# A change to a kernel

A Trainium2 kernel in Tile for eight cores. Each change is traced through the code before it is run; then its result is given, and at the end why.

## The inputs

From the reference program:

~~~python
D_MODEL = 1024
BATCH = 1
SEQ = 512
DEPTH = 1
DEC_BATCH = 1
DEC_SEQ = 1024
PAST_LEN = 128
HEAD_DIM = 64
H_A = 8
N_GROUPS_B = 3
HG_B = 4
H_B = N_GROUPS_B * HG_B
WINDOWS_B = (128, 512, 2048)
DILATIONS_B = (1, 4, 16)
BLK = 64
GRID_W = 64
WIN_ROWS = 8
WIN_COLS = 16
NUM_BUCKETS = 32
T5_MAX_DIST = 1024
D_FF = 4 * D_MODEL
EPS = 1e-6
NEG = -1e30
QA_W = H_A * HEAD_DIM
QB_W = H_B * HEAD_DIM
IN_W = 3 * QA_W + 3 * QB_W + 2 * D_MODEL
kernel_name = "hybrid_natten_dilated_encoder"
_drawn_inputs = setup_float32
def setup_float32(seed: int = 0) -> dict:
    key = jax.random.key(0)
    ks = jax.random.split(key, 16)
    f32 = jnp.float32
    def nrm(k, shape, scale):
        return jax.random.normal(k, shape, f32) * scale
    return {
        "x_prompt": nrm(ks[0], (BATCH, SEQ, D_MODEL), 1.0),
        "x_sample": nrm(ks[1], (DEC_BATCH, DEC_SEQ, D_MODEL), 1.0),
        "norm_mix": 1.0 + nrm(ks[2], (DEPTH, D_MODEL), 0.02),
        "w_in": nrm(ks[3], (DEPTH, D_MODEL, IN_W), D_MODEL ** -0.5),
        "q_norm_a": 1.0 + nrm(ks[4], (DEPTH, HEAD_DIM), 0.02),
        "k_norm_a": 1.0 + nrm(ks[5], (DEPTH, HEAD_DIM), 0.02),
        "q_norm_b": 1.0 + nrm(ks[6], (DEPTH, HEAD_DIM), 0.02),
        "k_norm_b": 1.0 + nrm(ks[7], (DEPTH, HEAD_DIM), 0.02),
        "rpb_a": nrm(ks[8], (DEPTH, H_A, 2 * WIN_ROWS - 1, 2 * WIN_COLS - 1), 0.1),
        "t5_bias": nrm(ks[9], (NUM_BUCKETS, H_B), 0.1),
        "w_branch_a": nrm(ks[10], (DEPTH, QA_W, D_MODEL), QA_W ** -0.5),
        "w_branch_b": nrm(ks[11], (DEPTH, HG_B * HEAD_DIM, D_MODEL), (HG_B * HEAD_DIM) ** -0.5),
        "w_out": nrm(ks[12], (DEPTH, D_MODEL, D_MODEL), D_MODEL ** -0.5),
        "norm_mlp": 1.0 + nrm(ks[13], (DEPTH, D_MODEL), 0.02),
        "w_up": nrm(ks[14], (DEPTH, D_MODEL, D_FF), D_MODEL ** -0.5),
        "w_down": nrm(ks[15], (DEPTH, D_FF, D_MODEL), D_FF ** -0.5),
    }
def setup_float32(seed=0):
    import zlib
    import numpy as np
    out = dict(_drawn_inputs(seed))
    spreads = {}
    factors = {'norm_mix': 8.0,
     'q_norm_a': 8.0,
     'k_norm_a': 8.0,
     'q_norm_b': 8.0,
     'k_norm_b': 8.0,
     'rpb_a': 6.992,
     't5_bias': 8.0,
     'norm_mlp': 8.609}
    for name, (base, spread) in spreads.items():
        noise = np.random.default_rng([zlib.crc32(name.encode()), seed]).standard_normal(out[name].shape)
        drawn = base * np.exp(spread * noise) if base else spread * noise
        out[name] = __import__('jax').numpy.asarray(drawn.astype(out[name].dtype))
    for name, factor in factors.items():
        out[name] = (out[name] * factor).astype(out[name].dtype)
    return out
def setup_inputs():
    return {k: jnp.asarray(v).astype(jnp.bfloat16) for k, v in setup_float32(0).items()}
~~~

## The kernel

This version passes the check below.

~~~python
from contextlib import ExitStack
import ml_dtypes
import numpy as np
import concourse.tile as tile
from concourse import bass, mybir
ACT = mybir.ActivationFunctionType
ALU = mybir.AluOpType
AX = mybir.AxisListType
F32 = mybir.dt.float32
BF = mybir.dt.bfloat16
F16 = mybir.dt.float16
EPS = 1e-6
NEG = -1e30
GROUPS = [list(range(8))]
NB = 6
SEQ_OF = [0, 0, 1, 1, 1, 1]
SEQ_BLOCKS = [[0, 1], [2, 3, 4, 5]]
Q1, Q2, K1, K2, Q0, QA, K0, KA, VA, V0, V1, V2 = [64 * i for i in range(12)]
SLOT_Q0, SLOT_QA = 4, 5
def input_shard_spec():
    return {"rpb_a": (None, ("core_a", "core_b", "hbm"), None, None)}
def _buckets(rel):
    half = 16
    ret = np.where(rel > 0, half, 0)
    n = np.abs(rel)
    max_exact = half // 2
    large = max_exact + (
        np.log(np.maximum(n, 1) / max_exact) / np.log(1024 / max_exact) * (half - max_exact)
    ).astype(np.int32)
    large = np.minimum(large, half - 1)
    return (ret + np.where(n < max_exact, n, large)).astype(np.int32)
def _t5_select(par):
    idx = np.arange(320)
    rel_own = 2 * (idx - 159)
    rel_oth = rel_own + 1 - 2 * par
    rel1 = 2 * (np.arange(512) - 255)
    rel2 = 2 * (np.arange(1024) - 511)
    cols = []
    for rel, dil in ((rel_own, 1), (rel_oth, 1), (rel1, 4), (rel2, 16)):
        valid = (rel % dil == 0) & (np.abs(rel) <= 64 * dil)
        m = np.zeros((33, len(rel)), np.float32)
        b = _buckets(rel)
        for j in range(len(rel)):
            m[b[j] if valid[j] else 32, j] = 1.0
        cols.append(m)
    return np.concatenate(cols, axis=1)
def _rpb_select(par):
    m = np.zeros((31, 192), np.float32)
    for role, k in enumerate((0, 1 - 2 * par, 2 * par - 1)):
        for i in range(64):
            dc = 2 * (i - 32) + k
            if abs(dc) <= 15:
                m[dc + 15, role * 64 + i] = 1.0
    return m
def _col_mask(par):
    m = np.zeros((128, 2, 2, 32), np.float32)
    a = np.arange(32)
    for qt in range(2):
        c = 2 * a + (par if qt == 0 else 1 - par)
        cs = np.clip(c - 8, 0, 48)
        for kt in range(2):
            kc = 2 * a + (par if kt == 0 else 1 - par)
            ok = (kc[None, :] >= cs[:, None]) & (kc[None, :] < cs[:, None] + 16)
            m[:, qt, kt, :] = np.tile(np.where(ok, 0.0, -NEG), (4, 1))
    return m
def _row_mask():
    m = np.zeros((128, 12), np.float32)
    for r in range(4):
        for rr in range(12):
            d = rr - 4 - r
            m[32 * r : 32 * r + 32, rr] = 0.0 if -4 <= d <= 3 else -NEG
    return m
def _flip_blocks():
    m = np.zeros((128, 128), np.float32)
    for r in range(4):
        for i in range(32):
            m[32 * r + 31 - i, 32 * r + i] = 1.0
    return m
def _bf(a):
    return np.ascontiguousarray(a).astype(ml_dtypes.bfloat16)
def kernel(tc, ins, outs):
    nc = tc.nc
    es = ExitStack()
    with es:
        _body(tc, nc, ins, outs, es)
def _body(tc, nc, ins, outs, es):
    xin = [ins["x_prompt"][0], ins["x_sample"][0]]
    w_in = ins["w_in"][0]
    eye = np.eye(128, dtype=np.float32)
    cst_c = nc.inline_tensor(_bf(np.stack([eye, -eye[::-1], -_flip_blocks()], axis=1)), name="c_mats")
    sel = np.zeros((2, 33, 2368), np.float32)
    for par in range(2):
        sel[par, :, 0:2176] = _t5_select(par)
        sel[par, 0:31, 2176:] = _rpb_select(par)
    sel_c = nc.inline_tensor(_bf(sel), name="c_sel")
    msk = np.stack(
        [np.concatenate([_col_mask(p).reshape(128, 128), _row_mask()], axis=1) for p in range(2)]
    ).astype(np.float32)
    msk_c = nc.inline_tensor(msk, name="c_msk")
    def ids(eng):
        pid = eng.snap(eng.partition_id())
        par = eng.snap(pid % 2)
        return pid, par
    pid_s, par_s = ids(nc.sync)
    oth_s = nc.sync.snap(1 - par_s)
    slot_s = nc.sync.snap(pid_s // 2)
    pid_a = nc.scalar.snap(nc.scalar.partition_id())
    slot_a = nc.scalar.snap(pid_a // 2)
    par_a = nc.scalar.snap(pid_a % 2)
    pid_g, par_g = ids(nc.gpsimd)
    slot_g = nc.gpsimd.snap(pid_g // 2)
    oth_g = nc.gpsimd.snap(1 - par_g)
    nc.scalar.preload_act_table_set("natural_log_exp_and_others")
    es.enter_context(nc.allow_non_contiguous_dma(reason="small strided parameter loads"))
    P = es.enter_context(tc.sbuf_pool(name="persist", bufs=1))
    W3 = es.enter_context(tc.sbuf_pool(name="small", bufs=3))
    M = es.enter_context(tc.sbuf_pool(name="main", bufs=1))
    PS = es.enter_context(tc.psum_pool(name="psum", bufs=1))
    class Ring:
        def __init__(self, *banks):
            self.banks, self.n = banks, 0
        def tile(self, shape, dtype, name):
            bank = self.banks[self.n % len(self.banks)]
            self.n += 1
            return PS.tile(shape, dtype, name=f"{name}{bank}", offset=2048 * bank)
    ps_mm, ps_s, ps_t, ps_v = Ring(0, 1, 2), Ring(3, 4), Ring(5, 6), Ring(7)
    SIZE = {F32: 4, BF: 2, F16: 2}
    class Region:
        def __init__(self, at, end):
            self.at, self.end = at, end
        def tile(self, shape, dtype, name):
            n = int(np.prod(shape[1:])) * SIZE[dtype]
            n = (n + 31) // 32 * 32
            t = M.tile(shape, dtype, name=name, offset=self.at)
            self.at += n
            assert self.at <= self.end, (name, self.at, self.end)
            return t
    K = 1024
    WAT = 164 * K
    mats = P.tile([128, 3, 128], BF, name="mats")
    identb, flip, flipb = mats[:, 0, :], mats[:, 1, :], mats[:, 2, :]
    identh = P.tile([128, 128], F16, name="identh")
    onesb = P.tile([128, 128], BF, name="onesb")
    nc.vector.memset(onesb[:], 1.0)
    gm_bf = P.tile([128, 2, 8], BF, name="gm_bf")
    gm = P.tile([128, 2, 8], F32, name="gm")
    gmix, gmlp = gm[:, 0, :], gm[:, 1, :]
    gq_bf = P.tile([128, 4], BF, name="gq_bf")
    gqk = P.tile([128, 2], F32, name="gqk")
    xT = P.tile([128, 8, 192], BF, name="xT")
    sig = P.tile([128, 16, 192], F16, name="sig")
    RA = P.tile([128, 4, 192], BF, name="RA")
    RB = P.tile([128, 4, 96], BF, name="RB")
    SAB = P.tile([128, 8, 192], BF, name="SAB")
    SA = SAB[0:64, :, :]
    SB = P.tile([128, 8, 96], BF, name="SB")
    R = Region(0, 36 * K)
    xg_ = {g0: R.tile([128, 2, 2, 1024], BF, f"xr{g0}") for g0 in (0, 2, 4)}
    Wq = R.tile([128, 8, 768], BF, "Wq")
    R = Region(36 * K, 60 * K)
    hT = [R.tile([128, 8, 512], F16, f"hT{i}") for i in range(3)]
    R = Region(WAT, WAT + 24 * K)
    t5sel = R.tile([33, 2368], BF, "t5sel")
    fsb = R.tile([1, 2176], BF, "fsb")
    msk_t = R.tile([128, 140], F32, "msk_t")
    rsb = R.tile([15, 192], BF, "rsb")
    rpbT = R.tile([31, 15], BF, "rpbT")
    t5s = R.tile([33, 3], BF, "t5s")
    nc.vector.memset(t5s[:], NEG)
    TT = R.tile([128, 1728], BF, "TT")
    FT = R.tile([128, 3, 12, 32], BF, "FT")
    zp = R.tile([96, 256], F32, "zp")
    zs = R.tile([96, 192], F32, "zs")
    R = Region(60 * K, 92 * K)
    wgate = [R.tile([128, 8, 512], BF, f"wgate{c}") for c in range(4)]
    R = Region(92 * K, WAT)
    QA_ = R.tile([128, 1536], F16, "QAz")
    QB = R.tile([128, 3, 768], F16, "QBz")
    KT = R.tile([128, 2, 1536], F16, "KT")
    VT = R.tile([128, 12, 256], F16, "VT")
    TAF = R.tile([128, 2, 3, 2, 4, 32], BF, "TAF")
    TAI = R.tile([128, 2, 3, 2, 4, 32], BF, "TAI")
    TB = R.tile([128, 1728], BF, "TB")
    S_t = [R.tile([128, 1280], F32, f"S{i}") for i in range(2)]
    P_t = [R.tile([128, 1344], F16, f"Pt{i}") for i in range(3)]
    PT_t = [R.tile([128, 8, 128], F16, f"PT{i}") for i in range(3)]
    sq_t = [R.tile([128, 512], F32, f"sq{i}") for i in range(3)]
    qn_t = [R.tile([128, 512], F16, f"qn{i}") for i in range(2)]
    PH_t = {r0: [R.tile([128, 2, 128], F16, f"PH{r0}_{i}") for i in range(1)] for r0 in (0, 96)}
    o_t = [R.tile([128, 128], F16, f"o{i}") for i in range(3)]
    for t in qn_t:
        nc.vector.memset(t[:], 0.0)
    nc.vector.memset(QA_[0:64, :], 0.0)
    nc.vector.memset(QB[64:128, 0:2, :], 0.0)
    nc.vector.memset(QB[0:64, 2, :], 0.0)
    xo_ = R.tile([96, 2, 1024], BF, "xo")
    xo = [xo_[:, e, :] for e in range(2)]
    xs = R.tile([96, 1024], F16, "xs")
    hTo = R.tile([128, 8, 192], F16, "hTo")
    R = Region(WAT, WAT + 24 * K)
    wa = R.tile([128, 4, 1024], BF, "wa")
    wb = R.tile([128, 2, 4, 1024], BF, "wb")
    rot = {}
    def nxt(lst):
        i = rot.get(id(lst), 0)
        rot[id(lst)] = i + 1
        return lst[i % len(lst)]
    wv = w_in.rearrange("(k p) c -> p k c", p=128)
    def load_x(g0, eng, par, oth):
        s = SEQ_OF[g0]
        b = g0 - SEQ_BLOCKS[s][0]
        view = xin[s].rearrange("(b i two) d -> two i b d", two=2, i=128)
        for o in range(2):
            eng.dma_start(
                out=xg_[g0][:, o, :, :],
                in_=view[bass.ds(par if o == 0 else oth, 1), :, b : b + 2, :].rearrange("o i b d -> (o i) b d"),
            )
    def wload(eng, off, base, idx):
        eng.dma_start(out=Wq[:, :, off : off + 64], in_=wv[:, :, bass.ds(idx * 64 + base, 64)])
    nc.sync.dma_start(out=mats[:], in_=cst_c[:, :, :])
    load_x(0, nc.sync, par_s, oth_s)
    for s, (lo, n) in enumerate(((0, 32), (32, 64))):
        view = xin[s].rearrange("(j p two) d -> j p (two d)", two=2, p=n)
        nc.scalar.dma_start(
            out=xo_[lo : lo + n, :, :].rearrange("p e d -> p (e d)"),
            in_=view[bass.ds(pid_a, 1), :, :].rearrange("j p d -> (j p) d"),
        )
    nc.scalar.dma_start(out=gm_bf[:, 0, :], in_=ins["norm_mix"][0].rearrange("(k p) -> p k", p=128))
    nc.scalar.dma_start(
        out=t5s[0:32, :],
        in_=ins["t5_bias"].rearrange("b (g s) -> s b g", g=3)[bass.ds(slot_a, 1), :, :].rearrange("o b g -> (o b) g"),
    )
    nc.scalar.dma_start(out=t5sel[:], in_=sel_c[bass.ds(par_a, 1), :, :].rearrange("o a b -> (o a) b"))
    for off, base in ((Q0, 1536), (K0, 2304), (V0, 3072), (Q1, 1536 + 256), (Q2, 1536 + 512), (K1, 2304 + 256),
                      (K2, 2304 + 512), (V1, 3072 + 256), (V2, 3072 + 512)):
        wload(nc.sync, off, base, slot_s)
    load_x(2, nc.sync, par_s, oth_s)
    colm = msk_t[:, 0:128].rearrange("p (a b) -> p a b", b=32)
    rowm = msk_t[:, 128:140]
    nc.vector.tensor_copy(gm[:, 0, :], gm_bf[:, 0, :])
    nc.vector.tensor_copy(identh[:], identb)
    msx = P.tile([128, 12], F32, name="msx")
    epsx = P.tile([128, 12], F32, name="epsx")
    rx = P.tile([128, 12], F32, name="rx")
    eps_t = P.tile([128, 1], F32, name="eps_t")
    nc.vector.memset(eps_t[:], EPS)
    def after(inst, prior, reason):
        tc.add_manual_dep(
            inst.ins, prior.ins.name,
            mybir.DependencyInfo(mybir.DependencyClass.Sync, mybir.DependencyReason.DATA),
            reason=reason,
        )
    def warm(n):
        pt = ps_v.tile([128, 512], F32, name="warm_ps")
        for _ in range(n):
            nc.tensor.matmul(
                pt[:], lhsT=onesb[:], rhs=onesb[:].unsqueeze(1).to_broadcast([128, 4, 128]), start=True, stop=True
            )
    def do_group(g0, prior=None):
        i0 = g0 // 2
        for kk in range(4):
            pt = ps_s.tile([128, 2, 512], BF, name="s_ps")
            for k2 in range(2):
                k = 2 * kk + k2
                for j in range(4):
                    tr = nc.tensor.transpose(
                        pt[:, k2, j * 128 : j * 128 + 128],
                        xg_[g0][:, j % 2, j // 2, k * 128 : k * 128 + 128],
                        identb,
                    )
                    if prior is not None and kk == 0:
                        after(tr, prior, "x arrives later")
            nc.scalar.activation(hT[i0][:, 2 * kk, :], pt[:, 0, :], ACT.Copy, scale=gmix[:, 2 * kk : 2 * kk + 1])
            nc.vector.tensor_scalar(
                hT[i0][:, 2 * kk + 1, :], pt[:, 1, :], gmix[:, 2 * kk + 1 : 2 * kk + 2], None, ALU.mult
            )
    def do_qkv(g, o, prior=None):
        t = 2 * g + o
        pos = t * 128
        h = hT[g // 2]
        hp = (t % 4) * 128
        ph = ps_mm.tile([128, 512], F32, name="mm_ps")
        if o == 0:
            pv = ps_mm.tile([128, 512], F32, name="mm_ps")
            for k in range(8):
                lhs = h[:, k, hp : hp + 128]
                mm = nc.tensor.matmul(ph[:], lhsT=lhs, rhs=Wq[:, k, 0:512], start=(k == 0), stop=(k == 7))
                if k == 0 and prior is not None:
                    after(mm, prior, "statistics first")
                mm = nc.tensor.matmul(pv[:, 0:256], lhsT=lhs, rhs=Wq[:, k, 512:768], start=(k == 0), stop=(k == 7))
            h0, nh, vsrc = 0, 8, pv[:, 0:256]
            heads = ph[:]
        else:
            for k in range(8):
                mm = nc.tensor.matmul(
                    ph[:, 0:320], lhsT=h[:, k, hp : hp + 128], rhs=Wq[:, k, 320:640], start=(k == 0), stop=(k == 7)
                )
                if k == 0 and prior is not None:
                    after(mm, prior, "weights arrive later")
            h0, nh, vsrc = 5, 3, ph[:, 192:320]
            heads = ph[:, 0:192]
        n = nh * 64
        sq = nxt(sq_t)
        nc.scalar.activation(sq[:, 0:n], heads, ACT.Square)
        ss = W3.tile([128, 8], F32, name="ss")
        nc.vector.tensor_reduce(
            ss[:, 0:nh], sq[:, 0:n].rearrange("p (h c) -> p h c", c=64), axis=AX.X, op=ALU.add
        )
        lq = W3.tile([128, 8], F32, name="lq")
        rq = W3.tile([128, 8], F32, name="rq")
        nc.scalar.activation(lq[:, 0:nh], ss[:, 0:nh], ACT.Ln, scale=1.0 / 64.0, bias=epsx[:, t : t + 1])
        nc.scalar.activation(rq[:, 0:nh], lq[:, 0:nh], ACT.Exp, scale=-0.5)
        nv = 256 if o == 0 else 128
        nc.scalar.activation(VT[:, t, 0:nv], vsrc, ACT.Copy, scale=rx[:, t : t + 1])
        qn = nxt(qn_t)
        nc.vector.tensor_tensor(
            qn[:, h0 * 64 : h0 * 64 + n].rearrange("p (h c) -> p h c", c=64),
            heads.rearrange("p (h c) -> p h c", c=64),
            rq[:, 0:nh].unsqueeze(2).to_broadcast([128, nh, 64]),
            op=ALU.mult,
        )
        pt = ps_t.tile([128, 4, 128], F16, name="t_ps")
        if o == 0:
            for i in range(4):
                nc.tensor.transpose(pt[:, i, :], qn[:, i * 128 : i * 128 + 128], identh[:])
            own_at = g * 128
            nc.scalar.activation(
                QB[0:64, 0:2, own_at : own_at + 128], pt[0:64, 0::2, :], ACT.Copy, scale=gqk[0:64, 0:1]
            )
            nc.vector.tensor_scalar(
                QB[64:128, 2, own_at : own_at + 128], pt[64:128, 0, :], gqk[64:128, 0:1], None, ALU.mult
            )
            nc.vector.tensor_scalar(QA_[64:128, pos : pos + 128], pt[64:128, 2, :], gqk[64:128, 1:2], None, ALU.mult)
            nc.scalar.copy(KT[:, :, pos : pos + 128], pt[:, 1::2, :])
        else:
            nc.tensor.transpose(pt[:, 0, :], qn[:, Q0 : Q0 + 128], identh[:])
            nc.tensor.transpose(pt[:, 1, :], qn[:, K0 : K0 + 128], identh[:])
            nc.vector.tensor_scalar(QA_[64:128, pos : pos + 128], pt[64:128, 0, :], gqk[64:128, 1:2], None, ALU.mult)
            nc.scalar.copy(KT[:, 1, pos : pos + 128], pt[:, 1, :])
        return mm
    msa = P.tile([96, 8, 2], F32, name="msa")
    for z, at, quads in ((zp, 128, (0,)), (zs, 32, (32, 64))):
        nc.gpsimd.memset(z[:], 0.0)
        for r in quads:
            nc.gpsimd.tensor_copy(z[r : r + 32, at + r : at + r + 32], identb[r : r + 32, r : r + 32])
    def own():
        mso = P.tile([96, 2], F32, name="mso")
        ro = P.tile([96, 2], F32, name="ro")
        for e in range(2):
            nc.scalar.activation(xs[:], xo[e], ACT.Square, scale=1.0 / 32.0, accum_out=mso[:, e : e + 1])
        with tc.manual_schedule(engines={mybir.EngineType.Pool}):
            for off, base in ((QA, 0), (KA, 512), (VA, 1024)):
                wload(nc.gpsimd, off, base, pid_g)
            for col, name in enumerate(("q_norm_b", "k_norm_b")):
                for lo in (0, 64):
                    nc.gpsimd.dma_start(
                        out=gq_bf[lo : lo + 64, col : col + 1], in_=ins[name][0].rearrange("(p o) -> p o", o=1)
                    )
            for col, name in enumerate(("q_norm_a", "k_norm_a")):
                nc.gpsimd.dma_start(
                    out=gq_bf[64:128, 2 + col : 3 + col], in_=ins[name][0].rearrange("(p o) -> p o", o=1)
                )
            with tc.collective(replica_groups=GROUPS, shared_outs=[msa[:]], sems=1) as cc:
                inc = cc.remote_dma_broadcast_einops(
                    msa[:], mso[:], remote_sem=cc.sems[0], repeat="R p e -> S p R e"
                )
                cc.wait_inc(cc.sems[0], inc, acquire=[msa[:]])
            load_x(4, nc.gpsimd, par_g, oth_g)
            nc.gpsimd.dma_start(out=msk_t[:], in_=msk_c[bass.ds(par_g, 1), :, :].rearrange("o a b -> (o a) b"))
            for t in PH_t[0] + PH_t[96] + P_t + o_t:
                nc.gpsimd.memset(t[:], 0.0)
            for c in (2, 3, 0, 1):
                nc.gpsimd.dma_start(out=wgate[c][:], in_=wv[:, :, 3840 + c * 512 : 3840 + c * 512 + 512])
        nc.sync.dma_start(out=rpbT[:], in_=ins["rpb_a"][0, 0].rearrange("r c -> c r"))
        lgo = P.tile([96, 2], F32, name="lgo")
        nc.scalar.activation(lgo[:], mso[:], ACT.Ln, bias=eps_t[0:96, :])
        nc.scalar.activation(ro[:], lgo[:], ACT.Exp, scale=-0.5)
        for e in range(2):
            pt = ps_t.tile([128, 8, 128], BF, name="t_ps")
            for k in range(8):
                nc.tensor.transpose(pt[:, k, 0:96], xo[e][:, k * 128 : k * 128 + 128], identb[0:96, 0:96])
            nc.vector.tensor_copy(xT[:, :, e * 96 : e * 96 + 96], pt[:, :, 0:96])
            nc.vector.tensor_scalar(xs[:], xo[e], ro[:, e : e + 1], None, ALU.mult)
            pt = ps_t.tile([128, 8, 128], F16, name="t_ps")
            for k in range(8):
                nc.tensor.transpose(pt[:, k, 0:96], xs[:, k * 128 : k * 128 + 128], identh[0:96, 0:96])
            nc.vector.tensor_tensor(
                hTo[:, :, e * 96 : e * 96 + 96],
                pt[:, :, 0:96],
                gmix.unsqueeze(2).to_broadcast([128, 8, 96]),
                op=ALU.mult,
            )
    def small_loads():
        nc.sync.dma_start(out=gm_bf[:, 1, :], in_=ins["norm_mlp"][0].rearrange("(k p) -> p k", p=128))
        nc.vector.scalar_tensor_tensor(
            gqk[:, 0:1], gq_bf[:, 0:1], -0.125, gq_bf[:, 1:2], op0=ALU.mult, op1=ALU.mult
        )
        nc.vector.scalar_tensor_tensor(
            gqk[64:128, 1:2], gq_bf[64:128, 2:3], -0.125, gq_bf[64:128, 3:4], op0=ALU.mult, op1=ALU.mult
        )
        nc.vector.tensor_copy(gm[:, 1, :], gm_bf[:, 1, :])
    par_v = nc.vector.snap(nc.vector.partition_id() % 2)
    oth_v = nc.vector.snap(1 - par_v)
    def stats():
        sp = ps_v.tile([128, 512], F32, name="stat_ps")
        for z, n, lo, step, hi in ((zp, 4, 0, 32, 128), (zs, 2, 4, 64, 64)):
            src = msa[:].rearrange("p (g j) e -> p j g e", j=n)
            cols = 16 // n
            for j in range(n):
                mm = nc.tensor.matmul(
                    sp[:, lo : lo + cols], lhsT=z[:, hi - step * j : hi - step * j + 128], rhs=src[:, j],
                    start=(j == 0), stop=(j == n - 1),
                )
        spv = sp[:, 0:12].rearrange("p (g e) -> p g e", e=2)
        msv = msx[:].rearrange("p (g o) -> p g o", o=2)
        for o, ix in enumerate((par_v, oth_v)):
            nc.vector.tensor_copy(msv[:, :, o : o + 1], spv[:, :, bass.ds(ix, 1)])
        nc.vector.tensor_scalar(epsx[:], msx[:], EPS, EPS, ALU.add, ALU.mult)
        lg = P.tile([128, 12], F32, name="lg")
        nc.scalar.activation(lg[:], msx[:], ACT.Ln, bias=eps_t[:])
        nc.scalar.activation(rx[:], lg[:], ACT.Exp, scale=-0.5)
        return mm
    fs = nc.dram_tensor("fs_scratch", [2176], BF)
    rs_d = nc.dram_tensor("rs_scratch", [15, 192], BF)
    def tables_a():
        for lo, n, g in ((0, 320, 0), (320, 320, 0), (640, 512, 1), (1152, 512, 2), (1664, 512, 2)):
            pt = ps_s.tile([128, 512], F32, name="s_ps")
            last = nc.tensor.matmul(pt[0:1, 0:n], lhsT=t5s[:, g : g + 1], rhs=t5sel[:, lo : lo + n], start=True, stop=True)
            nc.vector.tensor_copy(fsb[:, lo : lo + n], pt[0:1, 0:n])
        nc.sync.dma_start(out=fs[:].rearrange("(o n) -> o n", o=1), in_=fsb[:])
        def fsrc(off, dims):
            return bass.AP(tensor=fs, offset=off, ap=[[1, 128]] + dims)
        nc.sync.dma_start(out=TT[:, 448:832], in_=fsrc(640, [[1, 384]]))
        nc.sync.dma_start(out=TT[:, 832:1728], in_=fsrc(1152, [[1, 896]]))
        for lo, w, off in ((0, 32, 0), (64, 128, 32), (320, 32, 160), (384, 32, 0)):
            nc.sync.dma_start(
                out=TT[:, lo : lo + 2 * w].rearrange("p (a b) -> p a b", a=2), in_=fsrc(off, [[320, 2], [1, w]])
            )
        return last
    def tables_r():
        pt = ps_s.tile([128, 512], F32, name="s_ps")
        nc.tensor.matmul(pt[0:15, 0:192], lhsT=rpbT[:], rhs=t5sel[0:31, 2176:2368], start=True, stop=True)
        nc.vector.tensor_copy(rsb[:], pt[0:15, 0:192])
        nc.sync.dma_start(out=rs_d[:, :], in_=rsb[:])
        for r in range(4):
            for role in range(3):
                nc.sync.dma_start(
                    out=FT[32 * r : 32 * r + 32, role, :, :],
                    in_=bass.AP(tensor=rs_d, offset=(3 - r) * 192 + role * 64 + 1, ap=[[1, 32], [192, 12], [1, 32]]),
                )
    def tables_b():
        for lo in range(0, 1728, 512):
            n = min(512, 1728 - lo)
            pt = ps_s.tile([128, 512], F32, name="s_ps")
            nc.tensor.matmul(pt[:, 0:n], lhsT=flip, rhs=TT[:, lo : lo + n], start=True, stop=True)
            nc.scalar.copy(TB[:, lo : lo + n], pt[:, 0:n])
        for role in range(3):
            pt = ps_s.tile([128, 512], F32, name="s_ps")
            nc.tensor.matmul(
                pt[:, 0:384], lhsT=flipb, rhs=FT[:, role].rearrange("p a b -> p (a b)"), start=True, stop=True
            )
            for qt, kt in {0: ((0, 0), (1, 1)), 1: ((0, 1),), 2: ((1, 0),)}[role]:
                nc.vector.tensor_tensor(
                    TAF[:, qt, :, kt],
                    pt[:, 0:384].rearrange("p (d a b) -> p d a b", d=3, a=4),
                    colm[:, qt * 2 + kt, :].unsqueeze(1).unsqueeze(1).to_broadcast([128, 3, 4, 32]),
                    op=ALU.add,
                )
        for qt in range(2):
            for kt in range(2):
                nc.gpsimd.tensor_tensor(
                    TAI[:, qt, :, kt],
                    TAF[:, qt, :, kt],
                    rowm.rearrange("p (d a) -> p d a", d=3).unsqueeze(3).to_broadcast([128, 3, 4, 32]),
                    op=ALU.add,
                )
    def soft(S, P_, m, width):
        den = W3.tile([128, 1], F32, name="den")
        nc.scalar.activation(P_[:, 0:width], S[:, 0:width], ACT.Exp, bias=m, scale=-1.0, accum_out=den[:])
        rden = W3.tile([128, 1], F32, name="rden")
        nc.vector.reciprocal(rden[:], den[:])
        return rden
    def pv(chunks, copy, rden, lo):
        both = ps_v.tile([128, 128], F32, name="av_ps")
        av = both[:, 0:64]
        ot = both[:, 64:128].bitcast(F16)
        done = 0
        total = len(chunks)
        for c0 in range(0, total, 8):
            part = chunks[c0 : c0 + 8]
            pt = ps_t.tile([128, 8, 128], F16, name="t_ps")
            for i, (src, _, _) in enumerate(part):
                nc.tensor.transpose(pt[:, i, :], src, identh[:])
            PT = nxt(PT_t)
            rhs = []
            while len(rhs) < len(part):
                run = len(rhs)
                edge = part[run][1]
                end = run
                while end < len(part) and part[end][1] == edge:
                    end += 1
                if edge is None:
                    dst = PT
                    copy(PT[:, run:end, :], pt[:, run:end, :])
                    rhs += [PT[:, i, :] for i in range(run, end)]
                else:
                    assert end - run == 2
                    dst = nxt(PH_t[edge])
                    nc.vector.tensor_copy(dst[edge : edge + 32, :, :], pt[edge : edge + 32, run:end, :])
                    rhs += [dst[:, i, :] for i in range(2)]
            for i, (_, _, v) in enumerate(part):
                first = nc.tensor.matmul(av, lhsT=rhs[i], rhs=v, start=(done == 0), stop=(done == total - 1))
                done += 1
        o_ = nxt(o_t)
        nc.vector.tensor_scalar(o_[:, lo : lo + 64], av, rden[:], None, ALU.mult)
        nc.tensor.transpose(ot, o_[:], identh[:])
        return ot, first
    at_v = [
        [nc.vector.snap(par_v * 96 + s * 32), nc.vector.snap((1 - par_v) * 96 + s * 32)] for s in range(2)
    ]
    def send(copy, dst, av, lo, g, off):
        s = SEQ_OF[g]
        b = g - SEQ_BLOCKS[s][0]
        if s == 0:
            copy(
                dst[lo : lo + 64, 4 * b : 4 * b + 4, bass.ds(off, 32)],
                av[lo : lo + 64, :].rearrange("p (j c) -> p j c", j=4),
            )
        else:
            copy(
                dst[lo : lo + 64, 2 * b : 2 * b + 2, bass.ds(off, 64)],
                av[lo : lo + 64, :].rearrange("p (j c) -> p j c", j=2),
            )
    def attn_a(g, o):
        s = SEQ_OF[g]
        blocks = SEQ_BLOCKS[s]
        b, nb = g - blocks[0], len(blocks)
        lo_b, hi_b = max(b - 1, 0), min(b + 1, nb - 1)
        table = TAI if hi_b - lo_b == 2 else TAF
        width = (hi_b - lo_b + 1) * 256
        S = nxt(S_t)
        P_ = nxt(P_t)
        m = W3.tile([128, 4], F32, name="m")
        q = QA_[:, (2 * g + o) * 128 : (2 * g + o) * 128 + 128]
        bias = table[:, o].rearrange("p d k r c -> p (d k r c)")
        boff = (lo_b - b + 1) * 256
        base = (blocks[0] + lo_b) * 256
        for i, c0 in enumerate(range(0, width, 512)):
            n = min(512, width - c0)
            pt = ps_s.tile([128, 512], F32, name="s_ps")
            nc.tensor.matmul(pt[:, 0:n], lhsT=q, rhs=KT[:, 1, base + c0 : base + c0 + n], start=True, stop=True)
            nc.vector.tensor_tensor_reduce(
                S[:, c0 : c0 + n], pt[:, 0:n], bias[:, boff + c0 : boff + c0 + n], 1.0,
                3.0e38 if i == 0 else m[:, i - 1 : i], ALU.add, ALU.min, m[:, i : i + 1],
            )
        rden = soft(S, P_, m[:, i : i + 1], width)
        chunks = []
        for c in range(width // 128):
            chunks.append((P_[:, c * 128 : c * 128 + 128], None, VT[:, base // 128 + c, 0:64]))
        av, first = pv(chunks, nc.scalar.copy, rden, 0)
        send(nc.vector.tensor_copy, SA, av, 0, g, at_v[s][o])
        return first
    def attn_b(g):
        s = SEQ_OF[g]
        blocks = SEQ_BLOCKS[s]
        b, nb = g - blocks[0], len(blocks)
        has_p, has_n = b > 0, b < nb - 1
        S = nxt(S_t)
        P_ = nxt(P_t)
        m = W3.tile([128, 4], F32, name="m")
        q1, q0, q2 = (QB[:, i, g * 128 : g * 128 + 128] for i in range(3))
        k1 = k2 = KT[:, 0, :].rearrange("p (g o i) -> p g o i", o=2, i=128)
        k0 = KT[:, 1, :].rearrange("p (g o i) -> p g o i", o=2, i=128)
        T0, T1, T2 = TB[:, 0:448], TB[:, 448:832], TB[:, 832:1728]
        B0 = blocks[0]
        chunks = []
        n2 = nb * 128
        pt = ps_s.tile([128, 512], F32, name="s_ps")
        nc.tensor.matmul(pt[:, 0:n2], lhsT=q2, rhs=k2[:, B0 : B0 + nb, 0, :], start=True, stop=True)
        c2 = 128 * (3 - b)
        nc.vector.tensor_tensor_reduce(
            S[:, 0:n2], pt[:, 0:n2], T2[:, c2 : c2 + n2], 1.0, 3.0e38, ALU.add, ALU.min, m[:, 0:1]
        )
        for i in range(nb):
            chunks.append((P_[:, i * 128 : i * 128 + 128], None, VT[:, 2 * (B0 + i), 192:256]))
        off = n2
        lb, hb = max(b - 1, 0), min(b + 1, nb - 1)
        n1 = (hb - lb + 1) * 128
        pt = ps_s.tile([128, 512], F32, name="s_ps")
        nc.tensor.matmul(pt[:, 0:n1], lhsT=q1, rhs=k1[:, B0 + lb : B0 + hb + 1, 0, :], start=True, stop=True)
        c1 = (lb - b + 1) * 128
        nc.vector.tensor_tensor_reduce(
            S[:, off : off + n1], pt[:, 0:n1], T1[:, c1 : c1 + n1], 1.0, m[:, 0:1], ALU.add, ALU.min, m[:, 1:2]
        )
        for i in range(hb - lb + 1):
            chunks.append((P_[:, off + i * 128 : off + i * 128 + 128], None, VT[:, 2 * (B0 + lb + i), 128:192]))
        off += n1
        pt = ps_s.tile([128, 512], F32, name="s_ps")
        at = 0
        c0 = 64 if has_n else 0
        halo = []
        if not has_n:
            nc.tensor.matmul(pt[:, 0:64], lhsT=q0, rhs=k0[:, g - 1, :, 96:128], start=True, stop=True)
            halo.append((0, 96, g - 1))
            at = 64
        nc.tensor.matmul(pt[:, at : at + 256], lhsT=q0, rhs=k0[:, g, :, :], start=True, stop=True)
        main = off + at
        at += 256
        if has_n:
            nc.tensor.matmul(pt[:, at : at + 64], lhsT=q0, rhs=k0[:, g + 1, :, 0:32], start=True, stop=True)
            halo.append((at, 0, g + 1))
            at += 64
            if has_p:
                nc.tensor.matmul(pt[:, at : at + 64], lhsT=q0, rhs=k0[:, g - 1, :, 96:128], start=True, stop=True)
                halo.append((at, 96, g - 1))
                at += 64
        nc.vector.tensor_tensor_reduce(
            S[:, off : off + at], pt[:, 0:at], T0[:, c0 : c0 + at], 1.0, m[:, 1:2], ALU.add, ALU.min, m[:, 2:3]
        )
        for o in range(2):
            chunks.append((P_[:, main + o * 128 : main + o * 128 + 128], None, VT[:, 2 * g + o, 64:128]))
        for c, r0, gg in halo:
            for o in range(2):
                at0 = off + c + 32 * o - r0
                chunks.append((P_[:, at0 : at0 + 128], r0, VT[:, 2 * gg + o, 64:128]))
        rden = soft(S, P_, m[:, 2:3], off + at)
        av, first = pv(chunks, nc.vector.tensor_copy, rden, 64)
        send(nc.scalar.copy, SB, av, 64, g, 32 * s)
    def load_branch():
        after(nc.gpsimd.memset(wb[:], 0.0), late, "not urgent")
        nc.sync.dma_start(out=wa[:], in_=ins["w_branch_a"][0].rearrange("(p q) c -> p q c", q=4))
        for hd in range(4):
            for e in range(2):
                at = 32 * hd + 16 * e
                nc.sync.dma_start(
                    out=wb[at : at + 16, e, :, :],
                    in_=ins["w_branch_b"][0, hd * 64 : hd * 64 + 64, :].rearrange("(p q) c -> p q c", q=4),
                )
    def gates(c, prior=None):
        for m in range(4):
            pm = ps_mm.tile([128, 512], F32, name="mm_ps")
            for k in range(8):
                mm = nc.tensor.matmul(
                    pm[:, 0:192], lhsT=wgate[c][:, k, m * 128 : m * 128 + 128], rhs=hTo[:, k, :],
                    start=(k == 0), stop=(k == 7),
                )
                if prior is not None and k == 0:
                    after(mm, prior, "fill the exchange")
            nc.scalar.activation(sig[:, c * 4 + m, :], pm[:, 0:192], ACT.Tanh, scale=0.5)
    warm(26)
    do_group(0)
    own()
    warm(6)
    tables_a()
    st = stats()
    small_loads()
    do_qkv(0, 1, st)
    do_qkv(1, 1, st)
    tables_r()
    mm = do_qkv(0, 0, st)
    do_group(2, mm)
    do_qkv(1, 0, st)
    mm = do_qkv(2, 0)
    do_group(4, mm)
    do_qkv(2, 1)
    tables_b()
    do_qkv(3, 0)
    attn_a(0, 0)
    late = do_qkv(3, 1)
    attn_a(0, 1)
    do_qkv(4, 0)
    attn_a(1, 0)
    attn_b(0)
    do_qkv(5, 0)
    attn_a(1, 1)
    attn_b(1)
    do_qkv(4, 1)
    attn_a(2, 0)
    attn_a(2, 1)
    attn_b(2)
    do_qkv(5, 1)
    load_branch()
    w_up = ins["w_up"][0].rearrange("(k p) c -> p k c", p=128)
    w_dn = ins["w_down"][0].rearrange("(k p) c -> p k c", p=128)
    R = Region(0, 60 * K)
    up = [R.tile([128, 8, 512], BF, f"up{c}") for c in range(7)]
    for c in range(7):
        nc.sync.dma_start(out=up[c][:], in_=w_up[:, :, c * 512 : c * 512 + 512])
    ps_mm.banks, ps_v.banks = (0, 1), (7, 2)
    for g in (3, 4, 5):
        attn_b(g)
    split = "R (p q) S f -> S (R p) q f"
    with tc.collective(replica_groups=GROUPS, shared_outs=[RB[:], RA[:]], sems=2) as cc:
        inc = cc.remote_dma_broadcast_einops(
            RB[:], SB[64:128], remote_sem=cc.sems[0], rearrange=split, sizes={"q": 4}
        )
        cc.wait_inc(cc.sems[0], inc, acquire=[RB[:]])
        for g in (3, 4, 5):
            for o in range(2):
                late = attn_a(g, o)
        inc = cc.remote_dma_broadcast_einops(RA[:], SA, remote_sem=cc.sems[1], rearrange=split, sizes={"q": 4})
        cc.wait_inc(cc.sems[1], inc, acquire=[RA[:]])
    for c in (2, 3, 0, 1):
        gates(c, late if c == 1 else None)
    R = Region(60 * K, 92 * K)
    wo = R.tile([128, 8, 1024], BF, "wo")
    dn = [R.tile([128, 4, 1024], BF, f"dn{c}") for c in range(2)]
    nc.sync.dma_start(out=wo[:], in_=ins["w_out"][0].rearrange("(k p) c -> p k c", p=128))
    R = Region(92 * K, 148 * K)
    up.append(R.tile([128, 8, 512], BF, "up7"))
    dn += [R.tile([128, 4, 1024], BF, f"dn{c}") for c in range(2, 8)]
    R = Region(148 * K, WAT)
    x1 = R.tile([128, 8, 192], F32, "x1")
    mg = R.tile([128, 8, 192], BF, "mg")
    xg = R.tile([128, 8, 192], BF, "xg")
    t1_t = [R.tile([128, 192], F32, f"t1{i}") for i in range(3)]
    t2_t = [R.tile([128, 192], F32, f"t2{i}") for i in range(2)]
    R = Region(WAT, WAT + 24 * K)
    u = R.tile([128, 32, 192], BF, "u")
    ys_t = [R.tile([96, 2, 256], BF, f"ys{i}") for i in range(2)]
    rr = R.tile([128, 192], F32, "rr")
    rr0 = R.tile([128, 192], F32, "rr0")
    x2_t = [R.tile([128, 192], BF, f"x2{i}") for i in range(2)]
    yb_t = x2_t
    gate_dma = None
    t2 = Region(56 * K, 60 * K).tile([128, 8, 192], BF, "t2")
    for m in range(8):
        cs = slice(m * 128, m * 128 + 128)
        pb = ps_mm.tile([128, 512], F32, name="mm_ps")
        for e in range(2):
            for q in range(4):
                nc.tensor.matmul(
                    pb[:, e * 96 : e * 96 + 96], lhsT=wb[:, e, q, cs], rhs=RB[:, q, :], start=(e == 0 and q == 0),
                    stop=(e == 1 and q == 3), skip_group_check=True,
                )
        nc.vector.scalar_tensor_tensor(t2[:, m, :], sig[:, 8 + m, :], 1.0, pb[:, 0:192], op0=ALU.add, op1=ALU.mult)
    for m in range(8):
        cs = slice(m * 128, m * 128 + 128)
        pa = ps_s.tile([128, 512], F32, name="s_ps")
        for q in range(4):
            mm = nc.tensor.matmul(pa[:, 0:192], lhsT=wa[:, q, cs], rhs=RA[:, q, :], start=(q == 0), stop=(q == 3))
            if gate_dma is None:
                gate_dma = mm
        t1 = nxt(t1_t)
        nc.vector.scalar_tensor_tensor(t1[:], sig[:, m, :], 1.0, pa[:, 0:192], op0=ALU.add, op1=ALU.mult)
        (nc.vector if m % 4 == 3 else nc.gpsimd).tensor_tensor(mg[:, m, :], t1[:], t2[:, m, :], op=ALU.add)
    bulk = [(up[7], w_up[:, :, 7 * 512 : 8 * 512])]
    bulk += [(dn[c], w_dn[:, c * 4 : c * 4 + 4, :]) for c in range(8)]
    for dst, src in bulk:
        d = nc.sync.dma_start(out=dst[:], in_=src)
        after(d, gate_dma, "after the exchange")
    pms = ps_v.tile([128, 192], F32, name="av_ps")
    for m in range(8):
        pm = ps_mm.tile([128, 512], F32, name="mm_ps")
        for k in range(8):
            nc.tensor.matmul(
                pm[:, 0:192], lhsT=wo[:, k, m * 128 : m * 128 + 128], rhs=mg[:, k, :], start=(k == 0), stop=(k == 7)
            )
        nc.vector.scalar_tensor_tensor(x1[:, m, :], pm[:, 0:192], 0.5, xT[:, m, :], op0=ALU.mult, op1=ALU.add)
        nc.scalar.activation(xg[:, m, :], x1[:, m, :], ACT.Copy, scale=gmlp[:, m : m + 1])
        x2 = nxt(x2_t)
        nc.scalar.activation(x2[:], x1[:, m, :], ACT.Square)
        nc.tensor.matmul(pms[:], lhsT=onesb[:], rhs=x2[:], start=(m == 0), stop=(m == 7))
    nc.vector.tensor_scalar(rr0[:], pms[:], 1.0 / 1024.0, EPS, ALU.mult, ALU.add)
    nc.vector.reciprocal(rr[:], rr0[:])
    for m in range(32):
        wt = up[m // 4]
        pm = (ps_mm if m % 2 else ps_s).tile([128, 512], F32, name="mm_ps" if m % 2 else "s_ps")
        for k in range(8):
            nc.tensor.matmul(
                pm[:, 0:192], lhsT=wt[:, k, (m % 4) * 128 : (m % 4) * 128 + 128], rhs=xg[:, k, :],
                start=(k == 0), stop=(k == 7),
            )
        rl = nxt(t1_t)
        nc.scalar.activation(rl[:], pm[:, 0:192], ACT.Relu)
        nc.vector.tensor_tensor(u[:, m, :], rl[:], pm[:, 0:192], op=ALU.mult)
    R = Region(0, 56 * K)
    ya = [R.tile([96, 8, 512], BF, f"ya{c}") for c in range(3)] + [R.tile([96, 8, 256], BF, f"ya{c}") for c in (3, 4)]
    outv = [
        outs[0][0].rearrange("(j p two) c -> two p j c", two=2, p=32),
        outs[1][0].rearrange("(j p two) c -> two p j c", two=2, p=64),
    ]
    def down(m, t0, n):
        pm = (ps_mm if m % 2 else ps_s).tile([128, 512], F32, name="mm_ps" if m % 2 else "s_ps")
        for k in range(32):
            nc.tensor.matmul(
                pm[:, 0:n], lhsT=dn[k // 4][:, k % 4, m * 128 : m * 128 + 128], rhs=u[:, k, t0 : t0 + n],
                start=(k == 0), stop=(k == 31),
            )
        yt = nxt(t2_t)
        nc.vector.tensor_tensor(yt[:, 0:n], pm[:, 0:n], rr[:, t0 : t0 + n], op=ALU.mult)
        yb = nxt(yb_t)
        nc.vector.tensor_tensor(yb[:, 0:n], yt[:, 0:n], x1[:, m, t0 : t0 + n], op=ALU.add)
        pt = ps_t.tile([128, 2, 128], BF, name="t_ps")
        for e in range(n // 96):
            nc.tensor.transpose(pt[0:96, e, :], yb[:, e * 96 : e * 96 + 96], identb)
        return pt
    def store(e, pc, src, lo, n, s):
        (nc.sync if s else nc.scalar).dma_start(
            out=outv[s][e][:, :, pc * 256 : pc * 256 + 256], in_=src[lo : lo + n, :, :]
        )
    with tc.collective(replica_groups=GROUPS, shared_outs=[y[:] for y in ya], sems=5) as cc:
        def share(i, src):
            dst = ya[i][:]
            inc = cc.remote_dma_broadcast_einops(dst, src, remote_sem=cc.sems[i], repeat="R p f -> S p R f")
            cc.wait_inc(cc.sems[i], inc, acquire=[dst])
        for pc in range(3):
            ys = nxt(ys_t)
            for h in range(2):
                pt = down(2 * pc + h, 0, 192)
                nc.scalar.copy(ys[:, :, h * 128 : h * 128 + 128], pt[0:96, :, :])
            share(pc, ys[:].rearrange("p e c -> p (e c)"))
            for e in range(2):
                for s, (lo, n) in enumerate(((0, 32), (32, 64))):
                    store(e, pc, ya[pc][:, :, e * 256 : e * 256 + 256], lo, n, s)
        ys = nxt(ys_t)
        for e in range(2):
            for h in range(2):
                pt = down(6 + h, 96 * e, 96)
                nc.scalar.copy(ys[:, e, h * 128 : h * 128 + 128], pt[0:96, 0, :])
            share(3 + e, ys[:, e, :])
            for s, (lo, n) in enumerate(((0, 32), (32, 64))):
                store(e, 3, ya[3 + e], lo, n, s)
~~~

## The check

Each version is built for the chip and then run in the instruction-level simulator with its race detector on. The run must end, and the outputs must be finite and agree with the reference within bounds. A version can fail by a data race, a semaphore race, a deadlock, NaN or inf, wrong values, a read of memory that it has not written, or a refusal by the build. The simulator fills memory that was never written with NaN and refuses most reads of bytes that still belong to an earlier tile. Tile gives a tile its slot at its first write; tiles of one tag take their slots in the order in which the code first writes them, while other ready work may be reordered; a deadlock over slots is found when the kernel is built. The race detector takes semaphore waits and drains, with what follows from them, as order. Queue order serves between TensorE's matmuls and transposes, except in the row-tile case below; on another engine it does not order a compute instruction's write after an earlier compute instruction's read, whatever the distance. It also counts as data races, when nothing orders them, two engines on one PSUM bank and 32-partition quadrant, reads included; two matmuls from different row tiles of one tiling mode into one bank and quadrant; and two Pool instructions in which different Q7 cores both read or both write the same 16 partitions, the cores being counted from each operand's start partition. A wait on an engine's compute instruction covers its earlier compute instructions. Most reads of SBUF or PSUM bytes last written under another tensor's name are refused, padding included.

## Change 1, to the kernel above

~~~diff
--- before.py
+++ after.py
@@ -275,6 +275,11 @@
                 hT[i0][:, 2 * kk + 1, :], pt[:, 1, :], gmix[:, 2 * kk + 1 : 2 * kk + 2], None, ALU.mult
             )
     def do_qkv(g, o, prior=None):
+        steps = qkv_steps(g, o, prior)
+        mm = next(steps)
+        next(steps, None)
+        return mm
+    def qkv_steps(g, o, prior=None):
         t = 2 * g + o
         pos = t * 128
         h = hT[g // 2]
@@ -299,6 +304,7 @@
                     after(mm, prior, "weights arrive later")
             h0, nh, vsrc = 5, 3, ph[:, 192:320]
             heads = ph[:, 0:192]
+        yield mm
         n = nh * 64
         sq = nxt(sq_t)
         nc.scalar.activation(sq[:, 0:n], heads, ACT.Square)
@@ -337,7 +343,6 @@
             nc.tensor.transpose(pt[:, 1, :], qn[:, K0 : K0 + 128], identh[:])
             nc.vector.tensor_scalar(QA_[64:128, pos : pos + 128], pt[64:128, 0, :], gqk[64:128, 1:2], None, ALU.mult)
             nc.scalar.copy(KT[:, 1, pos : pos + 128], pt[:, 1, :])
-        return mm
     msa = P.tile([96, 8, 2], F32, name="msa")
     for z, at, quads in ((zp, 128, (0,)), (zs, 32, (32, 64))):
         nc.gpsimd.memset(z[:], 0.0)
@@ -346,8 +351,10 @@
     def own():
         mso = P.tile([96, 2], F32, name="mso")
         ro = P.tile([96, 2], F32, name="ro")
-        for e in range(2):
-            nc.scalar.activation(xs[:], xo[e], ACT.Square, scale=1.0 / 32.0, accum_out=mso[:, e : e + 1])
+        nc.scalar.activation(xs[:], xo[0], ACT.Square, scale=1.0 / 32.0, accum_out=mso[:, 0:1])
+        nc.vector.tensor_tensor_reduce(
+            S_t[0][0:96, 0:1024], xo[1], xo[1], 1.0 / 1024.0, 0.0, ALU.mult, ALU.add, mso[:, 1:2]
+        )
         with tc.manual_schedule(engines={mybir.EngineType.Pool}):
             for off, base in ((QA, 0), (KA, 512), (VA, 1024)):
                 wload(nc.gpsimd, off, base, pid_g)
@@ -390,18 +397,19 @@
                 gmix.unsqueeze(2).to_broadcast([128, 8, 96]),
                 op=ALU.mult,
             )
-    def small_loads():
+    def small_loads(st):
         nc.sync.dma_start(out=gm_bf[:, 1, :], in_=ins["norm_mlp"][0].rearrange("(k p) -> p k", p=128))
-        nc.vector.scalar_tensor_tensor(
+        g0 = nc.vector.scalar_tensor_tensor(
             gqk[:, 0:1], gq_bf[:, 0:1], -0.125, gq_bf[:, 1:2], op0=ALU.mult, op1=ALU.mult
         )
+        after(g0, st, "loads arrive later")
         nc.vector.scalar_tensor_tensor(
             gqk[64:128, 1:2], gq_bf[64:128, 2:3], -0.125, gq_bf[64:128, 3:4], op0=ALU.mult, op1=ALU.mult
         )
         nc.vector.tensor_copy(gm[:, 1, :], gm_bf[:, 1, :])
     par_v = nc.vector.snap(nc.vector.partition_id() % 2)
     oth_v = nc.vector.snap(1 - par_v)
-    def stats():
+    def stats(prior):
         sp = ps_v.tile([128, 512], F32, name="stat_ps")
         for z, n, lo, step, hi in ((zp, 4, 0, 32, 128), (zs, 2, 4, 64, 64)):
             src = msa[:].rearrange("p (g j) e -> p j g e", j=n)
@@ -411,6 +419,8 @@
                     sp[:, lo : lo + cols], lhsT=z[:, hi - step * j : hi - step * j + 128], rhs=src[:, j],
                     start=(j == 0), stop=(j == n - 1),
                 )
+                if lo == 0 and j == 0:
+                    after(mm, prior, "projections first")
         spv = sp[:, 0:12].rearrange("p (g e) -> p g e", e=2)
         msv = msx[:].rearrange("p (g o) -> p g o", o=2)
         for o, ix in enumerate((par_v, oth_v)):
@@ -422,10 +432,12 @@
         return mm
     fs = nc.dram_tensor("fs_scratch", [2176], BF)
     rs_d = nc.dram_tensor("rs_scratch", [15, 192], BF)
-    def tables_a():
+    def tables_a(prior):
         for lo, n, g in ((0, 320, 0), (320, 320, 0), (640, 512, 1), (1152, 512, 2), (1664, 512, 2)):
             pt = ps_s.tile([128, 512], F32, name="s_ps")
             last = nc.tensor.matmul(pt[0:1, 0:n], lhsT=t5s[:, g : g + 1], rhs=t5sel[:, lo : lo + n], start=True, stop=True)
+            if lo == 0:
+                after(last, prior, "statistics first")
             nc.vector.tensor_copy(fsb[:, lo : lo + n], pt[0:1, 0:n])
         nc.sync.dma_start(out=fs[:].rearrange("(o n) -> o n", o=1), in_=fsb[:])
         def fsrc(off, dims):
@@ -651,13 +663,15 @@
     do_group(0)
     own()
     warm(6)
-    tables_a()
-    st = stats()
-    small_loads()
-    do_qkv(0, 1, st)
-    do_qkv(1, 1, st)
+    early = [qkv_steps(0, 1), qkv_steps(1, 1)]
+    mms = [next(e) for e in early]
+    st = stats(mms[1])
+    small_loads(st)
+    for e in early:
+        next(e, None)
+    tables_a(st)
+    mm = do_qkv(0, 0, st)
     tables_r()
-    mm = do_qkv(0, 0, st)
     do_group(2, mm)
     do_qkv(1, 0, st)
     mm = do_qkv(2, 0)
~~~

### Trace

1. Hunks in order.
   - `do_qkv` becomes a driver over the generator `qkv_steps`.
   - `yield mm` splits that generator after its matmuls, which use `mm_ps` banks 0-2. The final `return mm` goes.
   - In `own`, the square sum of `xo[1]` moves from ScalarE to `tensor_tensor_reduce` on VectorE. It writes `S_t[0][0:96, 0:1024]` and `mso[:, 1:2]`.
   - `small_loads(st)` gains an edge from `st` to the first `gqk` write.
   - `stats(prior)` gains an edge to its first matmul (bank 7).
   - `tables_a(prior)` gains an edge to its first matmul (bank 3).
   - The main sequence starts two generators, runs stats and small loads, finishes both generators, then runs `tables_a`, `do_qkv(0, 0, st)`, `tables_r`.

2. Generator mechanics. In `do_qkv`, `next(steps)` runs to `yield mm` and returns the last matmul; `next(steps, None)` runs the tail to exhaustion. `late = do_qkv(3, 1)` and `mm = do_qkv(2, 0)` still receive the last projection matmul. In the early pair, locals `ph`, `heads`, `h0=5`, `nh=3`, `vsrc` live in separate frames, so the second start does not overwrite the first one's values. Every tail is emitted.

3. Are the early matmuls' operands written? `qkv_steps(0, 1)` has t=1, hp=128; `qkv_steps(1, 1)` has t=3, hp=384; both read `hT[0]`, filled by `do_group(0)` over columns 0-511. They read `Wq[:, k, 320:640]`, which is QA, K0, KA, VA, V0. K0 and V0 come from the sync `wload`s; QA, KA and VA from `wload(nc.gpsimd, ...)`, which stands in `own` ahead of the collective on Pool. So these matmuls need no exchanged statistics, and losing `prior=st` removes only a scheduling edge.

4. Does a tail read statistics before they exist? The tails read `epsx[:, t : t + 1]` and `rx[:, t : t + 1]` at t=1 and 3. Both are written in `stats`, called before `next(e, None)`. `gqk[64:128, 1:2]` is written in `small_loads`, also called before the tails. Program order gives Tile the writer first in each case.

5. PSUM rings, counted by hand.
   - `ps_mm`: starts take banks 0 and 1; `do_qkv(0, 0)` takes 2, then 0 for `pv`. The second bank-0 tile is first written after the bank-0 readers (Square, the `qn` multiply, the V copy) have been emitted, since both tails precede it.
   - `ps_s`: group 0 takes 3,4,3,4; `tables_a` 3,4,3,4,3; `tables_r` 4; group 2 follows from 3. `do_qkv` takes none, so moving it between the tables leaves the count the same.
   - `ps_t`: `own` takes 5,6,5,6, then the tails 5 and 6.
   - `ps_v`: the stat tile follows the warm tiles in bank 7.
   
   No tag has a later tile first written before an earlier one whose release depends on it.

6. Could holding banks 0 and 1 across the exchange jam? Between the starts and the tails, only `stats` (bank 7) allocates PSUM. The rotated `sq_t`, `qn_t` and the `W3` tags `ss`, `lq`, `rq` are taken only in the tails, one each per tail, against 3 buffers per tag. No slot is wanted twice there.

7. Do the new edges make a cycle? `mms[1]` → first stat matmul → ... → `st` → `g0`, the first table matmul, and `do_qkv(0, 0)`. Each points forward in program order. `st` also needs `msa`, whose broadcast needs `mso`. That in turn needs one ScalarE and one VectorE instruction reading only `xo_`, loaded by the scalar queue. VectorE's `g0`, which waits for `st`, is emitted after the reduction feeding `mso`, and `g0` is not upstream of any core's broadcast. No cycle, within a core or between cores.

8. Inside `stats`, the test is `lo == 0 and j == 0`. `lo` takes 0 then 4, so exactly one of six matmuls gets the edge. The rest follow it in the same bank: groups (4 matmuls, columns 0-3... with n=4, cols=4; then n=2, cols=8 at 4-11). The 12 columns match `sp[:, 0:12]`, and the returned `mm` is the last one.

9. The new reduction. Argument order against the attention use `1.0, 3.0e38, ALU.add, ALU.min, m[...]`: scale 1/1024, initial 0.0, mult, add, accumulator. The ScalarE form gave sum((x/32)^2), which equals sum(x²)/1024. Multiplying by the scale before or after the product gives the same value. Output and accumulator are fp32, so no narrow accumulation arises. Both SBUF inputs start at partition 0, the same quadrant, so the Trainium skill's hang condition on VectorE inputs from different quadrants is not met.

10. Are the scratch bytes safe? `S_t[0]` is [128, 1280] fp32; 96 rows × 1024 columns fit. It is its own tile in the 92K region, and `xo_`, `xs`, `hTo` are placed after it, so neither input overlaps. The next writer is `attn_a(0, 0)` under the same tile name; Tile tracks the write after write. That attention writes columns 0:512 (width of two blocks) and `soft` reads just that width, so the leftovers are never read.

11. Two engines write `mso`, columns 0 and 1, separate 4-byte words. The Ln over `mso[:]` and the broadcast depend on both writers; Tile generates waits on both, the Pool schedule being manual only in order. `xs` loses one ScalarE write; its VectorE rewrite still waits for the e=0 one, then transposes read whole rewritten data.

12. Table delay. `fsb`, the DRAM `fs`, and `TT` are written later, yet still before `tables_b`. The sync queue holds the `fs` store until the vector copies, the first of which waits on `st`; nothing upstream of `st` sits behind that store, because the weight, `xo` and `load_x(0)` DMAs were issued earlier. `rpbT` is also queued earlier in `own`. That closes the queue question.

13. `small_loads`: `gq_bf` columns are Pool DMAs before the collective. The edge on `g0` only delays it; the second multiply and the `gm` copy keep their own data waits.

14. Weighing: no certain or schedule-dependent fault was found. The riskiest new access is the VectorE write of `S_t[0]` with `mso[:, 1:2]`, closed by the distinct offsets and by the later `S` writes through the same tile. The forecast is a pass, with residual doubt on how the builder treats the scaled reduction.

Verdict before the run: it passes the check (chance of passing: 88 in 100).

### Result

The version passed the check.

## Why change 1 passed

A near version read memory that it had not written, or went out of bounds:

~~~text
concourse.bass_interp.WorkerFailure: Worker process crashed during simulation: 1 (exit code 1), 2 (exit code 1), 3 (exit code 1), 4 (exit code 1), 5 (exit code 1), 6 (exit code 1), 7 (exit code 1), 8 (exit code 1)
Worker 1 raised RuntimeError: Attempt to read data for sbuf tensor rx_207 (id: 72) accessed memory that's uninitialized
(The other workers' errors are in this exception's `raised`, and on stderr.)
~~~

From that version to this one:

~~~diff
--- before.py
+++ after.py
@@ -276,4 +276,9 @@
             )
     def do_qkv(g, o, prior=None):
+        steps = qkv_steps(g, o, prior)
+        mm = next(steps)
+        next(steps, None)
+        return mm
+    def qkv_steps(g, o, prior=None):
         t = 2 * g + o
         pos = t * 128
@@ -300,4 +305,5 @@
             h0, nh, vsrc = 5, 3, ph[:, 192:320]
             heads = ph[:, 0:192]
+        yield mm
         n = nh * 64
         sq = nxt(sq_t)
@@ -338,5 +344,4 @@
             nc.vector.tensor_scalar(QA_[64:128, pos : pos + 128], pt[64:128, 0, :], gqk[64:128, 1:2], None, ALU.mult)
             nc.scalar.copy(KT[:, 1, pos : pos + 128], pt[:, 1, :])
-        return mm
     msa = P.tile([96, 8, 2], F32, name="msa")
     for z, at, quads in ((zp, 128, (0,)), (zs, 32, (32, 64))):
@@ -659,7 +664,10 @@
     own()
     warm(6)
-    do_qkv(0, 1)
-    st = stats(do_qkv(1, 1))
+    early = [qkv_steps(0, 1), qkv_steps(1, 1)]
+    mms = [next(e) for e in early]
+    st = stats(mms[1])
     small_loads(st)
+    for e in early:
+        next(e, None)
     tables_a(st)
     mm = do_qkv(0, 0, st)
~~~

The easiest place to break was the tail of the two early projections. It reads `epsx[:, t : t + 1]`, then `rx[:, t : t + 1]` in the V copy, and `gqk[64:128, 1:2]`. `stats` writes the first two and `small_loads` the third.

The deciding rule comes from the code and from how Tile tracks accesses in the order written: a read waits only for a writer written before it. Here `yield mm` stops each generator after its matmuls. `stats(mms[1])` and `small_loads(st)` follow, and only then does `next(e, None)` emit the tails, so each read has its writer ahead of it.

The near version called `do_qkv(0, 1)` and `stats(do_qkv(1, 1))`, with both tails written before `stats`. Its message names `rx_207` as uninitialized. The reader is one of the two early copies into `VT`: only that copy reads `rx`, through `scale=rx[:, t : t + 1]`, and every later one is written after `stats`. `epsx` and `gqk` stood equally unwritten; the message does not name them.

In the kernel before the change, `st = stats()` and `small_loads()` stood before `do_qkv(0, 1, st)`, which protected the same reads.

The trace in hindsight. The forecast was right. Steps 2 to 4 decided it: the split at `yield mm`, operands that need no statistics, then `stats` and `small_loads` written before the tails.

Step 6 is false where it counts `qn_t` among items held "against 3 buffers per tag": `qn_t` is a list of 2, `range(2)`. The two early tails take one each, so its conclusion stands.

Step 14 put the main risk on `S_t[0]`; the near run points to the tails that step 4 closed. The pass settles the doubt over the scaled reduction for the builder and simulator; a chip was not run.

To carry over. When work is pulled ahead of a statistic, list every operand its later half reads, and check that each one's writer is written in the code before that half is emitted, since an edge on the matmuls cannot supply it.
